# A change to a kernel

A Trainium2 kernel in raw Bass. Each change is traced through the code before it is run; then its result is given, and at the end why.

## The inputs

From the reference program:

~~~python
D_MODEL = 1024
BATCH = 1
SEQ = 1024
DEPTH = 2
DEC_BATCH = 8
DEC_SEQ = 8
PAST_LEN = 2048
PAGE_SIZE = 128
F32 = jnp.float32
N_EVEN = (DEPTH + 1) // 2
N_ODD = DEPTH // 2
GLA_HEADS = 4
GLA_DK = 64
GLA_DV = 128
GLA_GATE_RANK = 16
GLA_TAU = 16.0
GLA_CHUNK = 16
DSA_HEADS = 8
DSA_KV_HEADS = 2
DSA_GROUP = DSA_HEADS // DSA_KV_HEADS
HEAD_DIM = 64
IDX_HEADS = 8
IDX_DIM = 64
DSA_TOPK = 256
DSA_QBLOCK = 128
SWA_HEADS = 16
SWA_KV_HEADS = 4
SWA_GROUP = SWA_HEADS // SWA_KV_HEADS
WINDOW = 128
ROPE_THETA = 150000.0
D_FF = -(-8 * D_MODEL // (3 * 256)) * 256
ALPHA = (2.0 * DEPTH) ** 0.25
BETA = (8.0 * DEPTH) ** -0.25
LN_EPS = 1e-5
RMS_EPS = 1e-6
EVEN_COLS = (GLA_HEADS * GLA_DK, GLA_HEADS * GLA_DK, GLA_HEADS * GLA_DV, GLA_HEADS * GLA_DV, GLA_GATE_RANK,
             DSA_HEADS * HEAD_DIM, DSA_KV_HEADS * HEAD_DIM, DSA_KV_HEADS * HEAD_DIM,
             IDX_HEADS * IDX_DIM, IDX_DIM, IDX_HEADS)
EVEN_MIX = GLA_HEADS * GLA_DV + DSA_HEADS * HEAD_DIM
def setup_inputs(seed: int = 0) -> dict:
    key = jax.random.key(seed)
    ks = iter(jax.random.split(key, 32))
    nrm = lambda shape, scale: jax.random.normal(next(ks), shape, F32) * scale
    n_pages = PAST_LEN // PAGE_SIZE
    n_used = DEC_BATCH * n_pages
    n_pool = n_used + (n_used + 3) // 4
    perm = jax.random.permutation(next(ks), n_pool)
    page_table = perm[:n_used].reshape(DEC_BATCH, n_pages).astype(jnp.int32)
    return {
        "x_prompt": nrm((BATCH, SEQ, D_MODEL), 1.0),
        "x_sample": nrm((DEC_BATCH, DEC_SEQ, D_MODEL), 1.0),
        "cache_k": nrm((N_EVEN, n_pool, PAGE_SIZE, DSA_KV_HEADS, HEAD_DIM), 1.0),
        "cache_v": nrm((N_EVEN, n_pool, PAGE_SIZE, DSA_KV_HEADS, HEAD_DIM), 1.0),
        "cache_idx": nrm((N_EVEN, n_pool, PAGE_SIZE, IDX_DIM), 1.0),
        "state_gla": nrm((N_EVEN, DEC_BATCH, GLA_HEADS, GLA_DK, GLA_DV), 1.0),
        "state_swa_k": nrm((N_ODD, DEC_BATCH, WINDOW, SWA_KV_HEADS, HEAD_DIM), 1.0),
        "state_swa_v": nrm((N_ODD, DEC_BATCH, WINDOW, SWA_KV_HEADS, HEAD_DIM), 1.0),
        "page_table": page_table,
        "w_in_even": nrm((N_EVEN, D_MODEL, sum(EVEN_COLS)), D_MODEL ** -0.5),
        "gla_gate_w2": nrm((N_EVEN, GLA_GATE_RANK, GLA_HEADS * GLA_DK), GLA_GATE_RANK ** -0.5),
        "gla_gate_b": nrm((N_EVEN, GLA_HEADS * GLA_DK), 0.1),
        "gla_norm_g": 1.0 + nrm((N_EVEN, GLA_DV), 0.02),
        "w_out_even": nrm((N_EVEN, EVEN_MIX, D_MODEL), EVEN_MIX ** -0.5 * BETA),
        "w_in_odd": nrm((N_ODD, D_MODEL, sum(ODD_COLS)), D_MODEL ** -0.5),
        "swa_sinks": nrm((N_ODD, SWA_HEADS), 1.0),
        "w_out_odd": nrm((N_ODD, ODD_MIX, D_MODEL), ODD_MIX ** -0.5 * BETA),
        "ffn_w_gu": nrm((DEPTH, D_MODEL, 2 * D_FF), D_MODEL ** -0.5),
        "ffn_w_down": nrm((DEPTH, D_FF, D_MODEL), D_FF ** -0.5 * BETA),
        "ln_g": 1.0 + nrm((DEPTH, 2, D_MODEL), 0.02),
        "ln_b": nrm((DEPTH, 2, D_MODEL), 0.02),
    }
def setup_inputs(seed=0):
    import zlib
    import numpy as np
    out = dict(_drawn_inputs(seed))
    spreads = {}
    factors = {'gla_norm_g': 31.054,
     'swa_sinks': 8.0,
     'cache_k': 4.07,
     'cache_v': 3.288,
     'cache_idx': 3.466}
    for name, (base, spread) in spreads.items():
        noise = np.random.default_rng([zlib.crc32(name.encode()), seed]).standard_normal(out[name].shape)
        drawn = base * np.exp(spread * noise) if base else spread * noise
        out[name] = __import__('jax').numpy.asarray(drawn.astype(out[name].dtype))
    for name, factor in factors.items():
        out[name] = (out[name] * factor).astype(out[name].dtype)
    return out
~~~

## The kernel

This version passes the check below. Parts that the changes do not touch are left out, as marked.

~~~python
from contextlib import ExitStack
import math
import concourse.bass as bass
from concourse import mybir
ALU = mybir.AluOpType
ACT = mybir.ActivationFunctionType
AX_X = mybir.AxisListType.X
F32 = mybir.dt.float32
F32R = mybir.dt.float32r
BF16 = mybir.dt.bfloat16
I32 = mybir.dt.int32
U8 = mybir.dt.uint8
P = 128
D = 1024
# ... lines 15 to 18 left out
NTOK = SEQ + NS
TILES = NT + 1
# ... lines 21 to 28 left out
D_FF = 2816
KF = D_FF // P
# ... lines 31 to 41 left out
AHEAD = 2
# ... lines 43 to 45 left out
def load_pages(eng, pages, n_pool, b, j0, j1, places, group=4):
# ... lines 47 to 58 left out
NP = 256
RING = 4
# ... lines 61 to 91 left out
def even_in(nc, st, A, C, O, x_tile, H, Hs, kv):
# ... lines 93 to 118 left out
    FIRST = NB * KD * 3 + 4
# ... lines 120 to 122 left out
    with ExitStack() as ctx:
        sb = lambda n, s, d=F32: ctx.enter_context(nc.sbuf_tensor(f"ine_{n}", s, d))
        sem = lambda n: st.sem(f"ine_{n}")
        raws = [sb("w", [P, KD, NP])]
        w_hi, w_lo = sb("w_hi", [P, RING, NP], F32R), sb("w_lo", [P, RING, NP], F32R)
        x_hi, x_lo = sb("x_hi", [P, KD, NTOK], F32R), sb("x_lo", [P, KD, NTOK], F32R)
# ... lines 129 to 131 left out
        ps = ctx.enter_context(nc.psum_tensor("ine_ps", [P, 8, 512], F32))
# ... lines 133 to 176 left out
        def split_hi(act, c, k):
# ... lines 178 to 182 left out
            nc.scalar.copy(w_hi[:, g % RING, 0:width[c]], raw_of(c)[:, k, 0:width[c]]).then_inc(w_split_hi, 1)
        def split_lo(eng, subtract, c, k):
            g, n = KD * c + k, width[c]
            eng.wait_ge(w_split_hi, g + 1)
            subtract(w_lo[:, g % RING, 0:n], raw_of(c)[:, k, 0:n], w_hi[:, g % RING, 0:n].bitcast(F32), ALU.subtract).then_inc(w_split, 1)
        def projection_units(pe, c0, c1, done):
            for c in range(c0, c1):
                for k in range(KD):
                    pe.wait_ge(w_split, KD * c + k + 1)
                    for u in range(NB):
                        if k == 0 and c > c0:
                            pe.wait_ge(done, NB * (c - 1 - c0) + u + 1)
# ... lines 195 to 201 left out
        def evict(act, c, u, done):
            act.wait_ge(bank_done, NB * c + u + 1)
            if c in STAGED and u < ND:
                wait_stage(act, c, u)
                nc.scalar.copy(stage[:, stage_no(c, u) % 4, :, :], ps[:, u, :].rearrange("p (t n) -> p t n", t=2)).then_inc(done, 1)
# ... lines 207 to 210 left out
            ins.then_inc(done, 1)
# ... lines 212 to 233 left out
        with ExitStack() as early, nc.Block() as block:
# ... lines 235 to 326 left out
            def _(pe):
# ... lines 328 to 369 left out
                def add_heads(m):
# ... lines 371 to 374 left out
                    nc.tensor.matmul(sums[NS * (c // 2):NS * (c // 2) + NS, c % 2, :], gw[:, p, :], relb[:, m % 2, 0:512],
                                     start=(p == 0), stop=(p == NB2 - 1), skip_group_check=True).then_inc(sum_done, 1)
# ... lines 377 to 395 left out
            def x_part(t, j):
                i, h = j // 2, j % 2
                return t[:, 4 * h:4 * h + 4, i * P:i * P + rows(i)]
# ... lines 399 to 401 left out
            def _(act):
                for j in range(2 * TILES):
                    act.wait_ge(t_done, j + 1)
                    nc.scalar.copy(x_part(x_hi, j), t_part(j)).then_inc(x_split_hi, 1)
# ... lines 406 to 495 left out
        S = gsb("S", [P, 2, DV])
# ... lines 497 to 547 left out
        with nc.Block() as block:
# ... lines 549 to 732 left out
            def _(act):
# ... lines 734 to 802 left out
                for i in range(NT):
                    for l in range(NL):
                        projection(passed[(i, l)])
                        if l == 0:
# ... lines 807 to 812 left out
                            else:
                                for j in range(TILES):
                                    gr = tile_of(j)[0:rows(j), C_GR:C_GR + 512]
                                    nc.scalar.activation(gr, gr, ACT.Silu).then_inc(silu_done, 1)
# ... lines 817 to 845 left out
            def _(pool):
                projection = low_parts(pool, nc.gpsimd.tensor_tensor, CW, NCH, RING)
                def gate(i):
# ... lines 849 to 976 left out
def dsa_out(nc, st, A, C, O, YTs, hT, bias_ahead, KI, KT, IKT, heads_T, lent, causal):
# ... lines 978 to 1035 left out
    with ExitStack() as ctx:
        sb = lambda n, s, d=F32: ctx.enter_context(nc.sbuf_tensor(f"dsa_{n}", s, d))
        sem = lambda n: st.sem(f"dsa_{n}")
        HT = sb("H", [P, RING_T, T_END])
# ... lines 1040 to 1054 left out
        X, YT = sb("X", [P, RING_X, D]), sb("YT", [P, 2, KD, P])
        stats, mv, rstd = sb("stats", [P, NO, 12]), sb("mv", [P, NO, 2]), sb("rstd", [P, NO, 1])
        ps = ctx.enter_context(nc.psum_tensor("dsa_ps", [P, 8, 512], F32))
# ... lines 1058 to 1077 left out
        def bank(name):
# ... lines 1079 to 1081 left out
        with nc.Block() as block:
# ... lines 1083 to 1120 left out
            def _(pe):
# ... lines 1122 to 1218 left out
                for n, (i, m) in enumerate(UNITS):
# ... lines 1220 to 1225 left out
                    for u in mine:
                        if u[2:] == (0, 0):
                            pe.wait_ge(t_read, number[("iq", BLOCK.index(u[1]))] + 1)
# ... lines 1229 to 1255 left out
            def _(act):
                def query_copy(name):
# ... lines 1258 to 1260 left out
                    nc.scalar.mul(to, bank(name).rearrange("p (a t) -> p a t", a=4), 1.0 if kind == "iq" else AS).then_inc(t_read, 1)
# ... lines 1262 to 1267 left out
                def scale_dots(u):
                    d, n = dot_no[u], min(512, (u[1] + 1) * P - 512 * u[3])
                    if u[2:] == (0, 0):
                        act.wait_ge(weighted, BLOCK.index(u[1]) - S0)
# ... lines 1272 to 1284 left out
                def copy_probs(i, n):
# ... lines 1286 to 1288 left out
                    for c in range(ptg(i)):
                        w = min(4, BLOCK[i] + 1 - 4 * c)
                        act.wait_ge(t_done, number[("p", i, n, c)] + 1)
                        nc.scalar.copy(PT[:, a % 2, 4 * c:4 * c + w, :],
                                       bank(("p", i, n, c))[:, 0:w * P].rearrange("p (a t) -> p a t", t=P)).then_inc(t_read, 1)
                def copy_x(j):
                    t = out_tile[j]
                    for hf in range(2):
                        act.wait_ge(t_done, number[("x", j, hf)] + 1)
                        nc.scalar.copy(hT[:, 4 * hf:4 * hf + 4, t * P:t * P + rows(t)],
                                       bank(("x", j, hf)).rearrange("p (k t) -> p k t", k=4)[:, :, 0:rows(t)]).then_inc(t_read, 1)
                def copy_y(i):
                    for hf in range(2):
# ... lines 1302 to 1304 left out
                        nc.scalar.copy(YT[:, i % 2, 4 * hf:4 * hf + 4, :],
                                       bank(("y", i, hf)).rearrange("p (a t) -> p a t", a=4)).then_inc(t_read, 1)
# ... lines 1307 to 1476 left out
def dsa_sample(nc, st, A, C, O, Hs, XT, bias_ahead, KI, prompt_KT, IKT, heads_T, lent, causal, pre):
# ... lines 1478 to 1481 left out
    FIRST = 2 + AHEAD
# ... lines 1483 to 1486 left out
    with ExitStack() as ctx:
        sb = lambda n, s, d=F32: ctx.enter_context(nc.sbuf_tensor(f"smp_{n}", s, d))
        sem = lambda n: st.sem(f"smp_{n}")
# ... lines 1490 to 1514 left out
        ps = ctx.enter_context(nc.psum_tensor("smp_ps", [P, 8, 512], F32))
# ... lines 1516 to 1547 left out
        with nc.Block() as block:
            @block.sync
            def _(sp):
# ... lines 1551 to 1561 left out
                sp.dma_start(IQ[:, 0, :], st.h_dram[BLOCK[FIRST] * P:(BLOCK[FIRST] + 1) * P, C_IQ - W0:C_END - W0]).then_inc(more_in, 16)
# ... lines 1563 to 1582 left out
            def _(pe):
# ... lines 1584 to 1606 left out
                for d, (a, h, c) in enumerate(dots):
# ... lines 1608 to 1633 left out
                for p in range(NP_):
# ... lines 1635 to 1641 left out
                    for c, (c0, n) in enumerate(CHUNKS):
# ... lines 1643 to 1689 left out
                for d, (h, c) in enumerate(first_dots):
# ... lines 1691 to 1711 left out
            def _(act):
# ... lines 1713 to 1726 left out
                for d, (a, h, c) in enumerate(dots):
# ... lines 1728 to 1776 left out
                for d, (h, c) in enumerate(first_dots):
# ... lines 1778 to 1783 left out
                for c in range(-(-(BLOCK[FIRST] + 1) * P // 512)):
# ... lines 1785 to 1860 left out
class LayerNorm:
    def __init__(self, st, ctx, tag, l, which, X, A, order=tuple(range(TILES))):
        nc = st.nc
        self.pos = {i: n for n, i in enumerate(order)}
# ... lines 1865 to 1902 left out
HALF_T = NTOK // 2
TOK2 = HALF_T // 2
KH = KD // 2
HALF_A = SEQ // 2
A11, A12, A21, A22 = (0, 0), (0, 1), (1, 0), (1, 1)
B11, B12, B21, B22 = (0, 0), (0, 1), (1, 0), (1, 1)
# ... lines 1909 to 1915 stand in the diff
    PER_PAIR = len(A_SUMS) * PARTS
    w_v = w.rearrange("(k p) n -> p k n", p=P)
    with ExitStack() as ctx:
        sem = lambda n: st.sem(f"{tag}_{n}")
        sb = lambda n, s, d=F32: ctx.enter_context(nc.sbuf_tensor(f"{tag}_{n}", s, d, side=side))
        def plain_and_low():
            shapes = (("q", [P, KD, NTOK]), ("e", [P, 3, KH, HALF_T]), ("wlo", [P, 2, 7, KH, P]))
            with ExitStack() as plain:
                full = [plain.enter_context(nc.sbuf_tensor(f"{tag}_{n}_full", d, F32, side=side)) for n, d in shapes]
            return full, [sb(n, d, F32R) for n, d in shapes]
        (_, e, w_t), (q_lo, e_lo, w_lo) = plain_and_low()
        x_hi = sb("x_hi", [P, 7, KH, HALF_T], F32R)
        u2, u3 = sb("u2", [P, 2, HALF_T]), sb("u3", [P, 2, HALF_T])
        raw = sb("raw", [P, 2, 2, KD, P])
        w_hi = sb("whi", [P, 2, 7, KH, P], F32R)
        x1, sg2 = sb("x1", [P, HALF_T]), sb("sg2", [P, HALF_T])
        pair = sb("pair", [P, CR, CW])
        ps = ctx.enter_context(nc.psum_tensor(f"{tag}_ps", [P, 6, 512], F32))
        w_in, a_out = [sem(f"w_in{k}") for k in range(2)], [sem(f"a_out{k}") for k in range(2)]
# ... lines 1935 to 1953 stand in the diff
            if s == S_B11:
                return raw[:, b, 0, 0:KH, :]
            if s == S_B21:
# ... lines 1957 to 1965 stand in the diff
            T = lambda s: w_t[:, b, s, :, :]
            return [(T(S_T1), b12, b11), (T(S_T2), b22, T(S_T1)), (T(S_T3), b22, b12), (T(S_T4), b21, T(S_T2))]
        def make_t_sums(eng, op, j):
            eng.wait_ge(w_in[j % 2], 32 * (j // 2 + 1))
            for n, (out, x, y) in enumerate(t_sums(j)):
# ... lines 1971 to 1977 stand in the diff
                      (DIF_122, 0), (DIF_122, 1)]
        EVEN_GATED, ODD_BOTTOM, ODD_GATED, LATER = range(0, 2), range(2, 5), range(5, 8), range(8, 10)
        TOP_READ, BOTTOM_READ, ALL_READ = 7, 8, 10
        with nc.Block() as block:
            @block.sync
            def _(sp):
# ... lines 1984 to 1988 left out
                def load(j):
                    for g in range(2):
                        sp.dma_start(raw[:, j % 2, g, :, :],
                                     w_v[:, :, g * D_FF + j * P:g * D_FF + j * P + P]).then_inc(w_in[j % 2], 16)
                load(0)
                load(1)
                for j in range(KF):
# ... lines 1996 to 2002 stand in the diff
                    else:
                        store_sums(j // 2, EVEN_GATED)
                    sp.wait_ge(prod2, 2 * (j + 1))
                    sp.dma_start(st.a_dram[j, :, HALF_T:NTOK], u3[:, j % 2, :]).then_inc(a_out[j % 2], 16)
                    if j % 2 == 1:
                        store_sums(j // 2, ODD_BOTTOM)
                    sp.wait_ge(prod1, 2 * (j + 1))
                    sp.dma_start(st.a_dram[j, :, 0:HALF_T], u2[:, j % 2, :]).then_inc(a_out[j % 2], 16)
# ... lines 2011 to 2099 stand in the diff
                    if j >= 2:
# ... lines 2101 to 2114 stand in the diff
                    gate_two(j)
            @block.gpsimd
            def _(pool):
                def pair_sums(i, which):
                    for q in which if 0 <= i < PAIRS else ():
                        (c, h), m = PAIR_ORDER[q], PER_PAIR * i + q
                        (hx, kx), sign, (hy, ky) = A_SUMS[c]
                        x, y = (u2, u3)[hx][:, kx, CW * h:CW * h + CW], (u2, u3)[hy][:, ky, CW * h:CW * h + CW]
                        if q == EVEN_GATED[0]:
                            pool.wait_ge(prod1, 4 * i + 2)
                        elif q == ODD_BOTTOM[0]:
                            pool.wait_ge(prod2, 4 * i + 4)
                        elif q == ODD_GATED[0]:
                            pool.wait_ge(prod1, 4 * i + 4)
                        if m >= CR:
                            pool.wait_ge(pair_out[m % CR], 16 * (m // CR))
# ... lines 2131 to 2137 stand in the diff
                        make_t_sums(pool, nc.gpsimd, j + 1)
                    if j % 2 == 0:
# ... lines 2140 to 2162 stand in the diff
                    for k in range(KH):
# ... lines 2164 to 2179 stand in the diff
                    for h in range(2):
                        dve.wait_ge(mm_done, product_end(j, S_B22, h))
                        u = u2[:, j % 2, hs(h)]
                        nc.vector.tensor_tensor(u, u, ps[:, B_BANK + h, 0:TOK2], ALU.add).then_inc(sum3, 1)
# ... lines 2184 to 2233 stand in the diff
    KH2, HT, HN, RB, RW, RA, TAIL = KF // 2, HALF_A, D // 2, 6, 4, 4, 3
    S_BANK = 7
    ADD, SUB = ALU.add, ALU.subtract
    FACTOR_A = [(A11,), (A11, ADD, A12), (A11, ADD, A22), (A12, SUB, A22), (A22,), (A21, ADD, A22), (A21, SUB, A11)]
    FACTOR_B = [(B12, SUB, B22), (B22,), (B11, ADD, B22), (B21, ADD, B22), (B21, SUB, B11), (B11,), (B11, ADD, B12)]
    INTO = [[(0, 1, ADD), (1, 1, ADD)], [(0, 0, SUB), (0, 1, ADD)], [(0, 0, ADD), (1, 1, ADD)], [(0, 0, ADD)],
# ... lines 2240 to 2248 left out
    raw_at = {n: r for r, n in enumerate(raw_steps)}
    pair_steps = [n for n in raw_steps if len(raw_pieces(n // KH2)) == 2]
    pair_at = {n: r for r, n in enumerate(pair_steps)}
    w_sum_steps = [n for n in range(STEPS) if len(FACTOR_B[n // KH2]) > 1]
    w_sum_at = {n: r for r, n in enumerate(w_sum_steps)}
    late_steps = [n for n in range(KH2 - 1, STEPS, KH2) if len(FACTOR_A[n // KH2]) > 1]
    late_at = {n: r for r, n in enumerate(late_steps)}
# ... lines 2256 to 2265 left out
    for r, n in enumerate(raw_steps):
# ... lines 2267 to 2284 left out
    with ExitStack() as ctx:
        sb = lambda n, s, d=F32: ctx.enter_context(nc.sbuf_tensor(f"{tag}_{n}", s, d))
        sem = lambda n: st.sem(f"{tag}_{n}")
        X, raw, a_raw = sb("X", [P, TILES, D]), sb("w", [P, RW, HN]), sb("a", [P, RA, HT])
# ... lines 2289 to 2291 left out
        w_hi, w_lo = sb("w_hi", [P, RB, HN], F32R), sb("w_lo", [P, RB, HN], F32R)
        a_hi, a_lo = sb("a_hi", [P, RB, HT], F32R), sb("a_lo", [P, RB, HT], F32R)
        s_a, s_sum, fold = sb("s_a", [P, 2, KH2, 2 * NS], F32R), sb("s_sum", [P, KH2, NS]), sb("fold", [P, NS])
        ps = ctx.enter_context(nc.psum_tensor(f"{tag}_ps", [P, 8, 512], F32))
# ... lines 2296 to 2306 left out
        t_done, t_copied, dch, stored = sem("transposed"), sem("copied"), sem("dve_step"), sem("stored")
        def w_source(n):
            return b22[:, n % KH2, :] if FACTOR_B[n // KH2] == (B22,) else raw[:, raw_at[n] % RW, :]
        def bank(p, t):
            return (4 * p + t) % 7
        with nc.Block() as block:
            @block.sync
            def _(sp):
# ... lines 2315 to 2318 left out
                def load_s(kh):
                    src = st.a_dram.rearrange("(k two) p t -> two p k t", two=2)
                    for q, (t0, t1) in enumerate(tokens(NT)):
                        sp.dma_start(s_raw[:, kh, :, q * NS // 2:(q + 1) * NS // 2], src[kh][:, :, t0:t1]).then_inc(s_in[kh], 16)
                def load_w(n):
                    p, k = divmod(n, KH2)
                    if n in raw_at:
# ... lines 2326 to 2328 left out
                        for q, (kh, ch) in enumerate(raw_pieces(p)):
                            if q == 1 and pair_at[n] >= 2:
                                sp.wait_ge(w_sum_done, w_sum_at[pair_steps[pair_at[n] - 2]] + 1)
                            to = raw[:, r % RW, :] if q == 0 else raw2[:, pair_at[n] % 2, :]
# ... lines 2333 to 2335 left out
                def load_a(n):
# ... lines 2337 to 2345 left out
                    else:
                        src = st.pair_dram[A_SUMS.index(f), k]
                    sp.dma_start(a_raw[:, n % RA, :], src).then_inc(a_in[n % RA], 16)
                for n in range(STEPS):
                    if n == RA - 1:
                        sp.wait_ge(a_out, 32 * (KF // 2))
# ... lines 2352 to 2363 left out
                    elif n == KH2 - 1:
                        for h in range(2):
                            for kh in range(2):
                                sp.dma_start(a_last[:, h, kh, :],
                                             st.a_dram[KF - 2 + kh][:, h * HALF_T:h * HALF_T + HT]).then_inc(last_in, 16)
# ... lines 2369 to 2371 left out
                    elif n == KH2 + 4:
                        load_x(0, 0, 4, 0, HN, x_left0)
                        for q, (t0, t1) in enumerate(tokens(NT)):
# ... lines 2375 to 2387 left out
            def _(pe):
                def tile_step(p, k, t):
                    n = p * KH2 + k
                    for j, (ap, wp) in enumerate(((a_hi, w_hi), (a_lo, w_hi), (a_hi, w_lo))):
                        last = nc.tensor.matmul(ps[:, bank(p, t), :], ap[:, n % RB, t * P:t * P + P], wp[:, n % RB, :],
                                                start=(k == 0 and j == 0), stop=(k == KH2 - 1 and j == 2), skip_group_check=True)
                    return last
                def sample_step(p, k):
                    n, slot = p * KH2 + k, SAMPLE_SLOT[p]
                    begins, ends = k == 0 and p in (0, 4), k == KH2 - 1 and p in (1, 5)
# ... lines 2398 to 2401 left out
                    nc.tensor.matmul(ps[:, S_BANK, :], s_a[:, slot, k, :], w_hi[:, n % RB, :], start=begins, stop=False,
                                     skip_group_check=True)
                    return nc.tensor.matmul(ps[0:NS, S_BANK, :], s_a[:, slot, k, 0:NS], w_lo[:, n % RB, :], start=False, stop=ends,
                                            skip_group_check=True)
# ... lines 2406 to 2422 left out
                for p in range(NPROD):
                    for k in range(KH2):
# ... lines 2425 to 2427 left out
                        if p == NPROD - 1 and k >= KH2 - TAIL:
                            continue
# ... lines 2430 to 2453 left out
            def _(act):
                def split(n):
# ... lines 2456 to 2461 left out
                    nc.scalar.copy(w_hi[:, n % RB, :], w_source(n)).then_inc(w_hi_done, 1)
# ... lines 2463 to 2483 left out
                act.wait_ge(a_out, 32 * (KF // 2))
# ... lines 2485 to 2536 left out
            def _(pool):
                for n in range(STEPS):
                    if n in w_sum_at:
# ... lines 2540 to 2542 left out
                        nc.gpsimd.tensor_tensor(raw[:, slot, :], raw[:, slot, :], second, sign).then_inc(w_sum_done, 1)
# ... lines 2544 to 2556 left out
            def _(dve):
# ... lines 2558 to 2566 left out
                def take(p, t):
                    if t < 3 or p == NPROD - 1:
                        dve.wait_ge(tile_done, 3 * p + t + 1)
                    else:
                        dve.wait_ge(step_done, KH2 * (p + 1))
                    for h, c, sign in INTO[p]:
                        if p == 0 and h == 0:
                            dve.wait_ge(*((x_first, 32) if t == 0 else (x_right, 32)))
                        elif p == 1 and t == 0 and c == 0:
                            dve.wait_ge(x_left0, 16)
                        elif p == 4 and t == 0 and h == 1:
                            dve.wait_ge(x_left1, 16)
                        add((p, t, h, c), 4 * h + t, c, sign, ps[:, bank(p, t), :])
# ... lines 2580 to 2598 left out
                dve.wait_ge(a_out, 32 * (KF // 2))
# ... lines 2600 to 2649 left out
def odd_in_projection(nc, st, A, C, w, XT, H, window, wo_in):
# ... lines 2651 to 2656 left out
    with ExitStack() as ctx:
        sb = lambda n, s, d=F32, **kw: ctx.enter_context(nc.sbuf_tensor(f"{tag}_{n}", s, d, **kw))
        sem = lambda n: st.sem(f"{tag}_{n}")
        raw = sb("w", [P, KD, NP])
        w_hi, w_lo = sb("w_hi", [P, RING, NP], F32R), sb("w_lo", [P, RING, NP], F32R)
        x_hi, x_lo = sb("x_hi", [P, KD, NTOK], F32R), sb("x_lo", [P, KD, NTOK], F32R)
        cs, sn = sb("cos", [P, TILES, 32]), sb("sin", [P, TILES, 32])
        xc, xs = sb("xc", [P, TILES, 4, 2, 32]), sb("xs", [P, 2, 4, 2, 32])
        ps = ctx.enter_context(nc.psum_tensor(f"{tag}_ps", [P, 8, 512], F32))
# ... lines 2666 to 2679 left out
        with nc.Block() as block:
            @block.sync
            def _(sp):
                for c in range(NCH):
                    if c >= 1:
                        sp.wait_ge(w_split, KD * c)
                    for a, b, n in chunks[c]:
                        sp.dma_start(raw[:, :, a:a + n], w_v[:, :, b:b + n]).then_inc(w_in, 16)
# ... lines 2688 to 2728 left out
            def copy_out(eng, op, parity, done, c):
                for b in range(NB):
                    u = NB * c + b
                    if u % 2 == parity:
# ... lines 2733 to 2736 left out
                        ins.then_inc(done, 1)
            @block.scalar
            def _(act):
                for c in range(NCH):
                    for k in range(KD):
                        if c == 0:
                            nc.scalar.copy(x_hi[:, k, :], XT[:, k, :]).then_inc(x_split_hi, 1)
# ... lines 2744 to 2748 left out
                        nc.scalar.copy(w_hi[:, g % RING, :], raw[:, k, :]).then_inc(w_split_hi, 1)
# ... lines 2750 to 2753 left out
            def _(dve):
# ... lines 2755 to 2762 left out
                for c in range(NCH):
                    for k in range(KD):
                        if c == 0:
                            dve.wait_ge(x_split_hi, k + 1)
                            nc.vector.tensor_tensor(x_lo[:, k, :], XT[:, k, :], x_hi[:, k, :].bitcast(F32), ALU.subtract).then_inc(x_split, 1)
# ... lines 2768 to 2799 left out
def swa_out(nc, st, A, C, O, H, YTs, hT, wo_hi, wo_lo):
# ... lines 2801 to 2823 left out
    with ExitStack() as ctx:
        sb = lambda n, s, d=F32: ctx.enter_context(nc.sbuf_tensor(f"odd_{n}", s, d))
        sem = lambda n: st.sem(f"odd_{n}")
        gb = sb("gb", [P, 2, D])
        X = sb("X", [P, RX, D])
# ... lines 2829 to 2835 left out
        ps = ctx.enter_context(nc.psum_tensor("odd_ps", [P, 8, 512], F32))
# ... lines 2837 to 2843 left out
        o_done, y_done, rs_ready, spread_ready, mm_done, added = sem("o"), sem("y"), sem("sums_inverted"), sem("sums_spread"), sem("mm_done"), sem("added")
        var_ready, std_ready, gained, scaled, norm_done = (sem("var_ready"), sem("std_ready"), sem("gained"), sem("scaled"),
                                                           sem("norm_done"))
        def bank(name):
# ... lines 2848 to 2864 left out
        with nc.Block() as block:
# ... lines 2866 to 2890 left out
            def _(pe):
# ... lines 2892 to 2954 left out
                def products(j, q):
# ... lines 2956 to 2967 left out
                    if q % 2 == 1:
                        last.then_inc(mm_done, 1)
# ... lines 2970 to 3022 left out
            def _(act):
                copy = nc.scalar.copy
                def y_hi(i, m):
# ... lines 3026 to 3028 left out
                    else:
                        act.wait_ge(mm_done, 2 * i + 2)
# ... lines 3031 to 3126 left out
            def _(dve):
# ... lines 3128 to 3168 left out
                def residual(j, c):
# ... lines 3170 to 3172 left out
                    dve.wait_ge(mm_done, 2 * j + c + 1)
# ... lines 3174 to 3226 left out
def swa_sample(nc, st, A, O, H, XT, window, wo_raw, wo_hi, wo_lo, wo_in):
# ... lines 3228 to 3230 left out
    with ExitStack() as ctx:
        sb = lambda n, s, d=F32: ctx.enter_context(nc.sbuf_tensor(f"sws_{n}", s, d))
        sem = lambda n: st.sem(f"sws_{n}")
# ... lines 3234 to 3240 left out
        ps = ctx.enter_context(nc.psum_tensor("sws_ps", [P, 8, 512], F32))
# ... lines 3242 to 3250 left out
        with nc.Block() as block:
# ... lines 3252 to 3303 left out
            def place_heads(op, half, done):
                for v in range(2):
                    for m in range(2):
                        src = ps[64 * v:64 * v + 64, half, :].rearrange("d (b m w s q) -> d m w s b q", b=4, m=2, w=2, s=4)
                        dst = XT[64 * v:64 * v + 64, 4 * m:4 * m + 4, 32 * half:32 * half + 32]
                        op(dst.rearrange("d s (b q) -> d s b q", b=4), src[:, m, v, :, :, :]).then_inc(done, 1)
# ... lines 3310 to 3388 left out
def rest(nc, st, A, C, O, hT, hs):
# ... lines 3390 to 3394 left out
    hs = ExitStack()
# ... lines 3396 to 3408 left out
    with ExitStack() as mix:
        mix.enter_context(nc.sbuf_tensor("YT_sample_place", [P, KD, NS], F32))
        mix.enter_context(nc.sbuf_tensor("H1_place", [P, NT, SCOLS], F32))
# ... lines 3412 to 3418 left out
class State:
# ... lines 3420 to 3427 left out
    def sem(self, name):
        s = self.nc.alloc_semaphore(name=name)
        self.phase_sems.append(s)
        return s
# ... lines 3432 to 3439 left out
    def sbuf(self, name, shape, dt=F32):
        return self.ctx.enter_context(self.nc.sbuf_tensor(name, shape, dt))
# ... lines 3442 to 3454 left out
def build(nc, A, C, O):
    with ExitStack() as ctx:
# ... lines 3457 to 3469 left out
        with ExitStack() as mix:
            Hs = mix.enter_context(nc.sbuf_tensor("Hs", [P, C_END], F32))
            with ExitStack() as ahead:
                ahead.enter_context(nc.sbuf_tensor("H_place", [P, NT, C_DK], F32))
# ... lines 3474 to 3487 left out
        hs = ExitStack()
# ... lines 3489 to 3521 left out
    sp = np.zeros((64, 4, 128), np.float32)
# ... lines 3523 to 3562 left out
~~~

## The check

Each version is built for the chip and then run in the instruction-level simulator with its race detector on. The run must end, and the outputs must be finite and agree with the reference within bounds. A version can fail by a data race, a semaphore race, a deadlock, NaN or inf, wrong values, a read of memory that it has not written, or a refusal by the build. The simulator fills memory that was never written with NaN and refuses most reads of bytes that still belong to an earlier tile. The race detector takes semaphore waits and drains, with what follows from them, as order. Queue order serves between TensorE's matmuls and transposes, except in the row-tile case below; on another engine it does not order a compute instruction's write after an earlier compute instruction's read, whatever the distance. It also counts as data races, when nothing orders them, two engines on one PSUM bank and 32-partition quadrant, reads included; two matmuls from different row tiles of one tiling mode into one bank and quadrant; and two Pool instructions in which different Q7 cores both read or both write the same 16 partitions, the cores being counted from each operand's start partition. A wait on an engine's compute instruction covers its earlier compute instructions. Most reads of SBUF or PSUM bytes last written under another tensor's name are refused, padding included.

## Change 1, to the kernel above

~~~diff
--- before.py
+++ after.py
@@ -1909,7 +1909,7 @@
 A_SUMS = [(A11, ALU.add, A12), (A11, ALU.add, A22), (A21, ALU.subtract, A11), (A21, ALU.add, A22), (A12, ALU.subtract, A22)]
 def ffn_up(nc, st, w, tag, q, side):
     S_B11, S_B21, S_T1, S_T2, S_T3, S_T4, S_B22 = range(7)
-    X_A11, X_A12, X_S1, X_S2, X_S3, X_A22, X_S4 = range(7)
+    X_A11, X_A12, X_S1, X_S2, X_S3, X_A22, X_S4, X_A21 = range(8)
     CR, CW = 3, 256
     PARTS = HALF_A // CW
     PAIRS = KF // 2 - 1
@@ -1935,19 +1935,26 @@
         t_made, hi_done, lo_done, mm_done = sem("t_made"), sem("whi_done"), sem("wlo_done"), sem("product_done")
         copied, gate1, gate2 = sem("copied"), sem("gate1_done"), sem("gate2_done")
         sum1, sum2, sum3, prod1, prod2 = (sem(n) for n in ("sum1_done", "sum2_done", "sum3_done", "prod1_done", "prod2_done"))
-        xhi_done, xlo_done = [sem(f"xhi{o}") for o in range(7)], [sem(f"xlo{o}") for o in range(7)]
+        xhi_done, xlo_done = [sem(f"xhi{o}") for o in range(8)], [sem(f"xlo{o}") for o in range(8)]
         pair_made, pair_out = sem("pair_made"), [sem(f"pair_out{k}") for k in range(CR)]
         s1_made, s2_made, s3_made, s4_made = (sem(n) for n in ("s1_made", "s2_made", "s3_made", "s4_made"))
         top, bottom = slice(0, HALF_T), slice(HALF_T, NTOK)
         a11, a12 = (lambda k: q[:, k, top]), (lambda k: q[:, KH + k, top])
         a21, a22 = (lambda k: q[:, k, bottom]), (lambda k: q[:, KH + k, bottom])
-        full = {X_A11: a11, X_A12: a12, X_S1: lambda k: e[:, 2, k, :], X_S2: a11, X_S3: a21, X_A22: a22, X_S4: a12}
+        full = {X_A11: a11, X_A12: a12, X_S1: lambda k: e[:, 2, k, :], X_S2: a11, X_S3: a21, X_A22: a22, X_S4: a12,
+                X_A21: a21}
         low = {X_A11: lambda k: e_lo[:, 0, k, :], X_A12: lambda k: e_lo[:, 1, k, :], X_S1: lambda k: e_lo[:, 2, k, :],
                X_S2: lambda k: q_lo[:, k, top], X_S3: lambda k: q_lo[:, k, bottom], X_A22: lambda k: q_lo[:, KH + k, bottom],
-               X_S4: lambda k: q_lo[:, KH + k, top]}
+               X_S4: lambda k: q_lo[:, KH + k, top], X_A21: lambda k: x_hi[:, X_S3, k, :]}
+        high = lambda x, k: x_hi[:, X_S4 if x == X_A21 else x, k, :]
         A_BANK, B_BANK, C_BANK = 0, 2, 4
         PRODUCTS = [(S_B11, X_A11, A_BANK), (S_B21, X_A12, C_BANK), (S_T1, X_S1, B_BANK), (S_T2, X_S2, A_BANK),
                     (S_T3, X_S3, A_BANK), (S_T4, X_A22, A_BANK), (S_B22, X_S4, B_BANK)]
+        S_B12 = S_T1
+        FIRST_WEIGHTS = [S_B11, S_B21, S_B12, S_B22]
+        FIRST = [(S_B11, X_A11, A_BANK), (S_B21, X_A12, A_BANK), (S_B12, X_A11, B_BANK), (S_B22, X_A12, B_BANK),
+                 (S_B11, X_A21, A_BANK), (S_B21, X_A22, A_BANK), (S_B12, X_A21, C_BANK), (S_B22, X_A22, C_BANK)]
+        TOP_GATE, TOP_UP, BOTTOM_GATE, LAST_A21, BOTTOM_UP = 1, 3, 5, 6, 7
         hs = lambda h: slice(TOK2 * h, TOK2 * h + TOK2)
         def weight(j, s):
             b = j % 2
@@ -1957,9 +1964,15 @@
                 return raw[:, b, 0, KH:KD, :]
             if s == S_B22:
                 return raw[:, b, 1, KH:KD, :]
+            if j == 0:
+                return raw[:, b, 1, 0:KH, :]
             return w_t[:, b, s, :, :]
         def product_end(j, s, h):
-            return 14 * j + 2 * s + h + 1
+            return 2 * len(FIRST) + (14 * (j - 1) + 2 * s + h + 1 if j else 0)
+        def first_end(n, h):
+            return 2 * n + h + 1
+        def split_no(j, s):
+            return len(FIRST_WEIGHTS) + 7 * (j - 1) + s + 1 if j else FIRST_WEIGHTS.index(s) + 1
         def t_sums(j):
             b = j % 2
             b11, b21, b12, b22 = raw[:, b, 0, 0:KH, :], raw[:, b, 0, KH:KD, :], raw[:, b, 1, 0:KH, :], raw[:, b, 1, KH:KD, :]
@@ -1971,7 +1984,7 @@
                 if j >= 2:
                     eng.wait_ge(mm_done, product_end(j - 2, S_T1 + n, 1))
                 if n == 1 or n == 3:
-                    eng.wait_ge(t_made, 4 * j + n - (n == 3))
+                    eng.wait_ge(t_made, 4 * (j - 1) + n - (n == 3))
                 op.tensor_tensor(out, x, y, ALU.subtract).then_inc(t_made, 1)
         SUM_12, SUM_122, DIF_211, SUM_212, DIF_122 = range(len(A_SUMS))
         PAIR_ORDER = [(DIF_211, 0), (DIF_211, 1), (SUM_122, 0), (SUM_122, 1), (SUM_212, 0), (SUM_12, 0), (SUM_12, 1), (SUM_212, 1),
@@ -1996,7 +2009,7 @@
                     if j % 2 == 0:
                         store_sums(j // 2 - 1, ODD_GATED)
                     if j + 2 < KF:
-                        sp.wait_ge(lo_done, 7 * (j + 1))
+                        sp.wait_ge(lo_done, split_no(j, S_B22))
                         load(j + 2)
                     if j % 2 == 0:
                         store_sums(j // 2 - 1, LATER)
@@ -2011,89 +2024,105 @@
                 sp.wait_ge(a_out[0], 32 * (KF // 2))
             @block.tensor
             def _(pe):
-                for j in range(KF):
+                def product(j, s, x, bank, h, begins, ends, new):
+                    for k in range(KH):
+                        if new and h == 0:
+                            pe.wait_ge(xlo_done[x], k + 1)
+                        wh, wl = w_hi[:, j % 2, s, k, :], w_lo[:, j % 2, s, k, :]
+                        xh, xl = high(x, k)[:, hs(h)], low[x](k)[:, hs(h)]
+                        for n, (wp, xp) in enumerate(((wh, xh), (wh, xl), (wl, xh))):
+                            last = nc.tensor.matmul(ps[:, bank + h, 0:TOK2], wp, xp, start=(begins and k == 0 and n == 0),
+                                                    stop=(ends and k == KH - 1 and n == 2), skip_group_check=True)
+                    last.then_inc(mm_done, 1)
+                for n, (s, x, bank) in enumerate(FIRST):
+                    pe.wait_ge(lo_done, split_no(0, s))
+                    for h in range(2):
+                        if n == TOP_UP + 1:
+                            pe.wait_ge(gate1, h + 1)
+                        product(0, s, x, bank, h, n % 2 == 0, n % 2 == 1, n in (0, 1, 4, 5))
+                for j in range(1, KF):
                     for s, x, bank in PRODUCTS:
-                        pe.wait_ge(lo_done, 7 * j + s + 1)
+                        pe.wait_ge(lo_done, split_no(j, s))
                         for h in range(2):
                             if s == S_T2:
-                                pe.wait_ge(copied, 6 * j + h + 1)
+                                pe.wait_ge(copied, 6 * (j - 1) + h + 1)
                             elif s == S_T3:
-                                pe.wait_ge(copied, 6 * j + 2 + h + 1)
+                                pe.wait_ge(copied, 6 * (j - 1) + 2 + h + 1)
                             elif s == S_T4:
-                                pe.wait_ge(copied, 6 * j + 4 + h + 1)
+                                pe.wait_ge(copied, 6 * (j - 1) + 4 + h + 1)
                             elif s == S_B22:
-                                pe.wait_ge(sum2, 2 * j + h + 1)
-                            elif j >= 1 and s == S_B11:
+                                pe.wait_ge(sum2, 2 * (j - 1) + h + 1)
+                            elif s == S_B11:
                                 pe.wait_ge(gate2, 2 * (j - 1) + h + 1)
-                            elif j >= 1 and s == S_B21:
-                                pe.wait_ge(sum1, 2 * (j - 1) + h + 1)
-                            elif j >= 1 and s == S_T1:
-                                pe.wait_ge(sum3, 2 * (j - 1) + h + 1)
-                            begins = s in (S_B11, S_B21, S_T1)
-                            for k in range(KH):
-                                if j == 0 and h == 0:
-                                    pe.wait_ge(xlo_done[x], k + 1)
-                                wh, wl = w_hi[:, j % 2, s, k, :], w_lo[:, j % 2, s, k, :]
-                                xh, xl = x_hi[:, x, k, hs(h)], low[x](k)[:, hs(h)]
-                                for n, (wp, xp) in enumerate(((wh, xh), (wh, xl), (wl, xh))):
-                                    last = nc.tensor.matmul(ps[:, bank + h, 0:TOK2], wp, xp, start=(begins and k == 0 and n == 0),
-                                                            stop=(k == KH - 1 and n == 2), skip_group_check=True)
-                            last.then_inc(mm_done, 1)
+                            elif j == 1 and s == S_B21:
+                                pe.wait_ge(prod2, h + 1)
+                            elif j == 1 and s == S_T1:
+                                pe.wait_ge(prod1, h + 1)
+                            elif s == S_B21:
+                                pe.wait_ge(sum1, 2 * (j - 2) + h + 1)
+                            elif s == S_T1:
+                                pe.wait_ge(sum3, 2 * (j - 2) + h + 1)
+                            product(j, s, x, bank, h, s in (S_B11, S_B21, S_T1), True,
+                                    j == 1 and x in (X_S1, X_S2, X_S3, X_S4))
             @block.scalar
             def _(act):
                 def w_part(j, s):
                     act.wait_ge(w_in[j % 2], 32 * (j // 2 + 1))
                     if j >= 2:
                         act.wait_ge(mm_done, product_end(j - 2, s, 1))
-                    if S_T1 <= s <= S_T4:
-                        act.wait_ge(t_made, 4 * j + s - S_T1 + 1)
+                    if j >= 1 and S_T1 <= s <= S_T4:
+                        act.wait_ge(t_made, 4 * (j - 1) + s - S_T1 + 1)
                     nc.scalar.copy(w_hi[:, j % 2, s, :, :], weight(j, s)).then_inc(hi_done, 1)
                 def x_part(x, made=None):
                     for k in range(KH):
                         if made is not None:
                             act.wait_ge(made, k + 1)
-                        nc.scalar.copy(x_hi[:, x, k, :], full[x](k)).then_inc(xhi_done[x], 1)
+                        nc.scalar.copy(high(x, k), full[x](k)).then_inc(xhi_done[x], 1)
                 def take(j, s, to):
                     for h in range(2):
                         act.wait_ge(mm_done, product_end(j, s, h))
                         nc.scalar.copy(to[:, hs(h)], ps[:, A_BANK + h, 0:TOK2]).then_inc(copied, 1)
                 def gate_one(j):
                     for h in range(2):
-                        act.wait_ge(sum1, 2 * j + h + 1)
+                        act.wait_ge(sum1, 2 * (j - 1) + h + 1)
                         nc.scalar.activation(x1[:, hs(h)], x1[:, hs(h)], ACT.Silu).then_inc(gate1, 1)
                 def gate_two(j):
-                    if j >= 1:
-                        act.wait_ge(prod2, 2 * j)
+                    act.wait_ge(prod2, 2 * j)
                     for h in range(2):
                         act.wait_ge(mm_done, product_end(j, S_T4, h))
                         nc.scalar.activation(sg2[:, hs(h)], ps[:, A_BANK + h, 0:TOK2], ACT.Silu).then_inc(gate2, 1)
                 x_part(X_A11)
                 x_part(X_A12)
-                w_part(0, S_B11)
-                w_part(0, S_B21)
+                for s in FIRST_WEIGHTS:
+                    w_part(0, s)
+                x_part(X_A21)
+                x_part(X_A22)
+                for h in range(2):
+                    act.wait_ge(mm_done, first_end(TOP_GATE, h))
+                    nc.scalar.activation(x1[:, hs(h)], ps[:, A_BANK + h, 0:TOK2], ACT.Silu).then_inc(gate1, 1)
                 x_part(X_S1, s1_made)
-                w_part(0, S_T1)
-                take(0, S_B11, x1)
-                w_part(0, S_T2)
+                w_part(1, S_B11)
+                w_part(1, S_B21)
                 x_part(X_S2, s2_made)
-                w_part(0, S_T3)
+                w_part(1, S_T1)
+                for h in range(2):
+                    act.wait_ge(mm_done, first_end(BOTTOM_GATE, h))
+                    nc.scalar.activation(sg2[:, hs(h)], ps[:, A_BANK + h, 0:TOK2], ACT.Silu).then_inc(gate2, 1)
+                w_part(1, S_T2)
+                act.wait_ge(mm_done, first_end(LAST_A21, 1))
                 x_part(X_S3, s3_made)
-                x_part(X_A22)
-                w_part(0, S_T4)
-                w_part(0, S_B22)
+                w_part(1, S_T3)
+                w_part(1, S_T4)
                 x_part(X_S4, s4_made)
-                for j in range(KF):
+                w_part(1, S_B22)
+                for j in range(1, KF):
                     more = j + 1 < KF
-                    if j >= 1:
-                        act.wait_ge(prod1, 2 * j)
-                        take(j, S_B11, x1)
+                    act.wait_ge(prod1, 2 * j)
+                    take(j, S_B11, x1)
                     if more:
                         w_part(j + 1, S_B11)
                         w_part(j + 1, S_B21)
                     gate_one(j)
-                    if j == 0:
-                        take(0, S_T2, u2[:, 0, :])
-                        take(0, S_T3, u3[:, 0, :])
                     if more:
                         w_part(j + 1, S_T1)
                         w_part(j + 1, S_T2)
@@ -2101,14 +2130,12 @@
                         act.wait_ge(a_out[j % 2], 32 * (j // 2))
                     if j >= 2:
                         act.wait_ge(pair_made, PER_PAIR * (j // 2 - 1) + (TOP_READ if j % 2 == 0 else ALL_READ))
-                    if j >= 1:
-                        take(j, S_T2, u2[:, j % 2, :])
+                    take(j, S_T2, u2[:, j % 2, :])
                     if more:
                         w_part(j + 1, S_T3)
                     if j >= 2 and j % 2 == 0:
                         act.wait_ge(pair_made, PER_PAIR * (j // 2 - 1) + BOTTOM_READ)
-                    if j >= 1:
-                        take(j, S_T3, u3[:, j % 2, :])
+                    take(j, S_T3, u3[:, j % 2, :])
                     if more:
                         w_part(j + 1, S_T4)
                         w_part(j + 1, S_B22)
@@ -2131,7 +2158,7 @@
                         nc.gpsimd.tensor_tensor(pair[:, m % CR, :], x, y, sign).then_inc(pair_made, 1)
                 for j in range(KF):
                     if j == 0:
-                        pool.wait_ge(xlo_done[X_S4], KH)
+                        pool.wait_ge(xlo_done[X_A22], KH)
                     if j % 2 == 0:
                         pair_sums(j // 2 - 1, ODD_GATED)
                     if j + 1 < KF:
@@ -2140,23 +2167,25 @@
                         pair_sums(j // 2 - 1, LATER)
                     else:
                         pair_sums(j // 2, EVEN_GATED)
+                    if j == 0:
+                        continue
                     for h in range(2):
                         pool.wait_ge(gate2, 2 * j + h + 1)
-                        pool.wait_ge(sum2, 2 * j + h + 1)
+                        pool.wait_ge(sum2, 2 * (j - 1) + h + 1)
                         nc.gpsimd.tensor_tensor(u3[:, j % 2, hs(h)], u3[:, j % 2, hs(h)], sg2[:, hs(h)], ALU.mult).then_inc(prod2, 1)
                     if j % 2 == 1:
                         pair_sums(j // 2, ODD_BOTTOM)
                     for h in range(2):
                         pool.wait_ge(gate1, 2 * j + h + 1)
-                        pool.wait_ge(sum3, 2 * j + h + 1)
+                        pool.wait_ge(sum3, 2 * (j - 1) + h + 1)
                         nc.gpsimd.tensor_tensor(u2[:, j % 2, hs(h)], u2[:, j % 2, hs(h)], x1[:, hs(h)], ALU.mult).then_inc(prod1, 1)
                 pool.wait_ge(prod1, 2 * KF)
             @block.vector
             def _(dve):
                 def w_part(j, s):
-                    dve.wait_ge(hi_done, 7 * j + s + 1)
-                    if s == S_T1 or s == S_T2:
-                        dve.wait_ge(t_made, 4 * j + (2 if s == S_T1 else 4))
+                    dve.wait_ge(hi_done, split_no(j, s))
+                    if j >= 1 and (s == S_T1 or s == S_T2):
+                        dve.wait_ge(t_made, 4 * (j - 1) + (2 if s == S_T1 else 4))
                     nc.vector.tensor_tensor(w_lo[:, j % 2, s, :, :], weight(j, s),
                                             w_hi[:, j % 2, s, :, :].bitcast(F32), ALU.subtract).then_inc(lo_done, 1)
                 def x_part(x, after=None):
@@ -2164,16 +2193,16 @@
                         dve.wait_ge(xhi_done[x], k + 1)
                         if after is not None:
                             dve.wait_ge(after, k + 1)
-                        nc.vector.tensor_tensor(low[x](k), full[x](k), x_hi[:, x, k, :].bitcast(F32),
+                        nc.vector.tensor_tensor(low[x](k), full[x](k), high(x, k).bitcast(F32),
                                                 ALU.subtract).then_inc(xlo_done[x], 1)
                 def first_sums(j):
                     for h in range(2):
-                        dve.wait_ge(copied, 6 * j + h + 1)
+                        dve.wait_ge(copied, 6 * (j - 1) + h + 1)
                         dve.wait_ge(mm_done, product_end(j, S_B21, h))
                         nc.vector.tensor_tensor(x1[:, hs(h)], x1[:, hs(h)], ps[:, C_BANK + h, 0:TOK2], ALU.add).then_inc(sum1, 1)
                 def second_sums(j):
                     for h in range(2):
-                        dve.wait_ge(copied, 6 * j + 4 + h + 1)
+                        dve.wait_ge(copied, 6 * (j - 1) + 4 + h + 1)
                         u = u3[:, j % 2, hs(h)]
                         nc.vector.tensor_tensor(u, u, ps[:, B_BANK + h, 0:TOK2], ALU.add).then_inc(sum2, 1)
                 def third_sums(j):
@@ -2184,50 +2213,54 @@
                 def x_sums(made, out, x, y, op):
                     for k in range(KH):
                         nc.vector.tensor_tensor(out(k), x(k), y(k), op).then_inc(made, 1)
+                def first_outputs(out, end, bank, gate, gated, done):
+                    for h in range(2):
+                        dve.wait_ge(mm_done, first_end(end, h))
+                        dve.wait_ge(gated, h + 1)
+                        nc.vector.tensor_tensor(out[:, 0, hs(h)], ps[:, bank + h, 0:TOK2], gate[:, hs(h)], ALU.mult).then_inc(done, 1)
                 x_part(X_A11)
                 x_part(X_A12)
-                w_part(0, S_B11)
-                w_part(0, S_B21)
+                for s in FIRST_WEIGHTS:
+                    w_part(0, s)
                 x_sums(s1_made, full[X_S1], a21, a22, ALU.add)
-                make_t_sums(dve, nc.vector, 0)
+                x_part(X_A21)
+                x_part(X_A22, s1_made)
+                dve.wait_ge(xlo_done[X_A21], KH)
                 x_sums(s3_made, full[X_S3], a11, a21, ALU.subtract)
-                dve.wait_ge(s1_made, KH)
                 dve.wait_ge(s3_made, KH)
+                dve.wait_ge(xlo_done[X_A11], KH)
                 x_sums(s2_made, full[X_S2], full[X_S1], a11, ALU.subtract)
-                w_part(0, S_T1)
+                first_outputs(u2, TOP_UP, B_BANK, x1, gate1, prod1)
                 x_part(X_S1, s2_made)
-                first_sums(0)
-                dve.wait_ge(s2_made, KH)
+                w_part(1, S_B11)
+                w_part(1, S_B21)
                 dve.wait_ge(xlo_done[X_A12], KH)
                 x_sums(s4_made, full[X_S4], a12, full[X_S2], ALU.subtract)
-                w_part(0, S_T2)
+                w_part(1, S_T1)
                 x_part(X_S2, s4_made)
-                w_part(0, S_T3)
+                first_outputs(u3, BOTTOM_UP, C_BANK, sg2, gate2, prod2)
+                w_part(1, S_T2)
                 x_part(X_S3)
-                x_part(X_A22)
-                w_part(0, S_T4)
-                w_part(0, S_B22)
+                w_part(1, S_T3)
+                w_part(1, S_T4)
                 x_part(X_S4)
-                for j in range(KF):
+                w_part(1, S_B22)
+                for j in range(1, KF):
                     more = j + 1 < KF
                     if more:
                         w_part(j + 1, S_B11)
                         w_part(j + 1, S_B21)
-                    if j >= 1:
-                        first_sums(j)
-                    else:
-                        second_sums(0)
+                    first_sums(j)
                     if more:
                         w_part(j + 1, S_T1)
                         w_part(j + 1, S_T2)
                         w_part(j + 1, S_T3)
-                    if j >= 1:
-                        second_sums(j)
+                    second_sums(j)
                     if more:
                         w_part(j + 1, S_T4)
                         w_part(j + 1, S_B22)
                     third_sums(j)
-                dve.wait_ge(sum3, 2 * KF)
+                dve.wait_ge(sum3, 2 * (KF - 1))
     uses = PER_PAIR * PAIRS
     return a_out[1], [(pair_out[k], 16 * len(range(k, uses, CR))) for k in range(CR)]
 def ffn_down(nc, st, A, l, tag, XT, y_out, a_out, pairs_out):
~~~

### Trace

1. The diff in order.
 - `X_A21` becomes an eighth operand. There are eight `xhi`/`xlo` semaphores. `high` sends X_A21 to `x_hi` slot 6, and `low` sends it to slot 4.
 - `FIRST` lists eight plain products for j = 0, on banks 0-5.
 - `product_end`, `first_end` and `split_no` renumber `mm_done`, `hi_done` and `lo_done`. `t_made` is shifted by one j.
 - SP: the wait before `load(j + 2)` uses `split_no`.
 - PE: `product`, a FIRST loop, then j from 1, with shifted `copied`, `sum1`, `sum2`, `sum3` waits and new `prod1`/`prod2` waits at j = 1.
 - Act: new prologue, with Silu straight from PSUM into `x1` and `sg2`.
 - Pool: first wait on `xlo_done[X_A22]`; no gating at j = 0.
 - DVE: new prologue; `first_outputs` writes `u2[:, 0]` and `u3[:, 0]` and increments `prod1`/`prod2`.

2. Weight counters. Act and DVE both run FIRST_WEIGHTS (0, 1, 2, 6), then j = 1 in order 0 to 6. `split_no(0, S_B22)` = 4, `split_no(1, S_B11)` = 5, `split_no(1, S_B22)` = 11, `split_no(2, S_B11)` = 12. Each j from 1 has seven increments, so these agree. `load(2)` waits `lo_done` 4, after both splits of raw slot 0; no T sums read raw slot 0 at j = 0. `load(3)` waits 11, which follows the T sums of j = 1 through `t_made` 4.

3. `mm_done`. FIRST gives 16 increments, numbered 1 to 16. `product_end(1, 0, 0)` = 17 and `product_end(1, 6, 1)` = 30; j = 2 starts at 31. `product_end(0, ...)` is 16 for every s, so reuse of weight slot 0 at j = 2 waits for the whole of FIRST. This closes.

4. T sums. Pool makes j = 1 first: the waits are `t_made` 1 and 2, with the fourth increment reaching 4. Act needs s - 2 + 1, giving 1..4. DVE's in-place low parts for T1 and T2 wait 2 and 4, after the T sums that still read them. At j = 2 the numbers are 5..8. Closed.

5. PSUM banks. FIRST n = 0,1 use banks 0-1; n = 2,3 banks 2-3; n = 4,5 wait `gate1` 1 and 2 before restarting banks 0-1; n = 6,7 use 4-5. At j = 1, S_B11 waits `gate2` 1,2 (Act's Silu read of 0-1), S_B21 waits `prod2` 1,2 (DVE's read of 4-5), and S_T1 waits `prod1` 1,2 (DVE's read of 2-3). `begins` is true on even n, so each pair is one group per bank. Banks close.

6. Are the operands overwritten too soon? Low X_A21 sits in `x_hi` slot 4, and Act waits `first_end(LAST_A21, 1)` = 14 before writing S3 there. Slot 6 is rewritten by `x_part(X_S4, s4_made)`, after that same wait, and DVE's read of slot 6 is covered by its `xlo_done[X_A21]` wait before s3. If `q_lo` shares q's bytes, as `plain_and_low` suggests, the low of A22 destroys a22 in place; `x_part(X_A22, s1_made)` waits for each s1 read. S3 over a21 follows the `xlo_done[X_A21]` wait, and S2 over a11 follows `s3_made` and `xlo_done[X_A11]`. S4 over a12 follows `xlo_done[X_A12]`. Closed.

7. Counters with two incrementing engines. `prod1` gets 1,2 from DVE and 3,4 from Pool. Pool's j = 1 products wait `sum3` 1,2, which need S_B22 of j = 1, issued after PE waited `prod1` 1,2. `prod2`'s Pool increments wait `sum2`, whose `copied` 5,6 follow S_T3, behind PE's `prod2` waits. So no wait can be met by a wrong increment. The final `prod1` is 2 + 2*21 = 44 = 2*KF, and the final `sum3` is 42. `copied` gives 6 per j from 1, and its waits use j - 1.

8. Can the prologue block? `gate1` needs Act past A21 and A22 and `mm_done` 3,4; PE reaches those with A11, A12 and the first weights. DVE's `first_outputs(u2, ...)` needs `mm_done` 7,8 and `gate1`. Pool's T sums for j = 1 need only `xlo_done[X_A22]`. Act's bottom gate needs 11,12, which need the low parts of A21/A22, already produced. No cycle is visible.

9. Who reads `u2[:, 0]` and `u3[:, 0]`? SP stores u3 after `prod2` 2 and u2 after `prod1` 2, each under its own counter. Pool also reads them in `pair_sums`. At j = 1 the call is `pair_sums(0, EVEN_GATED)`, with q = 0, 1. `PAIR_ORDER[0]` is `(DIF_211, 0)`, and `A_SUMS[2]` is `(A21, ALU.subtract, A11)`. So `(hx, kx)` = (1, 0) gives x = `u3[:, 0, 0:256]`, and `(hy, ky)` = (0, 0) gives y = `u2[:, 0, 0:256]`. The only wait on the products is `pool.wait_ge(prod1, 4 * i + 2)`, that is `prod1` >= 2.

10. Does `prod1` >= 2 still cover u3? Before the change, Pool incremented `prod2` for u3 and afterwards `prod1` for u2, so a wait on `prod1` covered the earlier u3 instructions. Now DVE issues `first_outputs(u2, TOP_UP, ..., prod1)` first. `first_outputs(u3, BOTTOM_UP, ..., prod2)` comes much later, after the S1 low parts, two weight parts, s4, a third weight part and the S2 low parts. A wait on `prod1` 2 therefore covers u2 only.

11. Could another wait on Pool order it? Before `pair_sums` at j = 1, Pool runs `make_t_sums(pool, nc.gpsimd, 2)`. That waits `w_in[0]` >= 64, which follows `lo_done` 4 only, then `mm_done` >= `product_end(0, ...)` = 16, then its own `t_made`. `mm_done` 16 is PE's last FIRST product, and PE waits on `prod2` only afterwards, at j = 1's S_B21. DVE's u3 writes themselves wait for `mm_done` 15 and 16, so that value is their start condition, not their end. The wait `gate2 >= 2 * j + h + 1` comes after `pair_sums` in the loop. Nothing orders Pool's read of `u3[:, 0, 0:256]` after DVE's write of `u3[:, 0, 0:272]`; q = 1, over columns 256-511, also meets the second half.

12. Which symptom comes first? After `mm_done` 16 Pool still has four T sums over 512 elements per partition, so DVE may well have written u3 by then and the bytes may be good. If DVE lags, Pool reads u3 unwritten. In either timing the pair of accesses lacks a semaphore path, which the race detector reports if the write has come first.

13. Remaining places: `ODD_BOTTOM` and `ODD_GATED` wait `prod2` 4 and `prod1` 4, which Pool itself produces in the old order. From i = 1 on, both even products come from Pool, u3 first, so the defect is limited to pair 0. `x1` and `sg2` reuse at j = 1 waits `prod1` 2 and `prod2` 2. These close.

14. Weighing: counters, banks and operand slots hold. The one fault is DVE's u3 write against Pool's `DIF_211` read at i = 0, unordered because the two j = 0 products changed order and engine. It is present on every schedule as a missing order; an unwritten read is only possible. The forecast is a data race.

Verdict before the run: it fails with a data race (chance of passing: 5 in 100).

### Result

The version failed with a data race.

~~~text
RaceCondition: Single-core race (core 0)
READ(ffn0u_u3) without proper synchronization with prior op WRITE(ffn0u_u3) which is DVE instruction #1317, but this READ is only synchronized with DVE instructions through #1301.
Prior Instruction I-19963 : DVE TensorTensor wait:S[ffn0u_gate2_done]>=1 out=[dt.float32@ffn0u_u3_set:[[1088, 128], [1, 272]]] in=[dt.float32@ffn0u_ps_set+2048:[[3072, 128], [1, 272]], dt.float32@ffn0u_sg2_set:[[544, 128], [1, 272]]] op=AluOpType.mult  update:S[ffn0u_prod2_done]++1
Current Instruction I-19170 :  PL TensorTensor wait:S[ffn0u_prod1_done]>=2 out=[dt.float32@ffn0u_pair_set:[[768, 128], [1, 256]]] in=[dt.float32@ffn0u_u3_set:[[1088, 128], [1, 256]], dt.float32@ffn0u_u2_set:[[1088, 128], [1, 256]]] op=AluOpType.subtract  update:S[ffn0u_pair_made]++1
~~~

## Trying a fix

Steps 9 to 11 found this: the PL subtract waiting `prod1` >= 2 reads `u3`, while DVE #1317, which increments `prod2`, lies beyond the covered #1301. The pair's first gated sum must also wait for `prod2`, at `4 * i + 2`; only pair 0 lacks that order.

~~~diff
--- before.py
+++ after.py
@@ -2150,4 +2150,5 @@
                         if q == EVEN_GATED[0]:
                             pool.wait_ge(prod1, 4 * i + 2)
+                            pool.wait_ge(prod2, 4 * i + 2)
                         elif q == ODD_BOTTOM[0]:
                             pool.wait_ge(prod2, 4 * i + 4)
~~~

At i = 0 the added wait needs both `prod2` increments of DVE, so both halves of `u3[:, 0, :]` are ordered before q = 0 and 1. For later i, Pool has already made the last of the `4 * i + 2` increments itself. The wait could deadlock if DVE needed later Pool work, but DVE's path to `first_outputs(u3, ...)` needs only the T sums of j = 1, already issued. A second race behind the first remains the main risk. Chance of passing: 88 in 100.

The patched version passed the check.

The run confirms that one added wait clears the reported race and leaves none behind, in the check only; the patched version was not run on a chip. The patch cures the fault and gives up no part of the change. The wait is slightly wider than q = 0 needs: columns 0 to 255 of `u3` lie in its first half, so `prod2` >= 1 would order that read, while q = 1 needs both halves.

## Why change 1 failed

A semaphore wait on compute instructions orders the increments that it counts and, by the check's description, the earlier compute instructions of the engine that made them; a product issued later on that engine stays outside. Before the change, Pool made both products and the pair sums itself, u3 before u2, so its `prod1` wait also covered u3.

The Trainium skill's architecture page calls unsynchronised access by parallel engines a real hazard, so a chip can read u3 too early, depending on timing (not run).

The trace in hindsight. The forecast was right, by the real cause. Steps 9 to 11 decided it, and the instruction numbers of the message agree with the list in step 10. The passing run of the patched version bears it out.

Step 8 is false where it says "Pool's T sums for j = 1 need only `xlo_done[X_A22]`": `make_t_sums` also waits `w_in[1]` >= 32 and `t_made` 1 and 2. These do not change the verdict.

The result settles the question of step 11, whether another Pool wait ordered the pair: none did. Step 6 partly rested on an assumption that low and full operands share bytes, and step 4's in-place remark on the same.

To carry over. When a change moves a producer to another engine or swaps the order of two producers, recheck every consumer that waits on one counter and reads both buffers, since that wait covered the other buffer only through the old order.
